# A change to a kernel

A Trainium2 kernel in Tile for eight cores. Each change is traced through the code before it is run; then its result is given, and at the end why.

## The inputs

From the reference program:

~~~python
D_MODEL = 2048
BATCH = 1
SEQ = 256
DEPTH = 1
S5_WIDTH = D_MODEL // 2
S5_GROUP = 16
S5_GROUPS = S5_WIDTH // S5_GROUP
S5_STATE = 64
S5_DT_MIN = 0.001
S5_DT_MAX = 0.1
DN_HEADS = 8
DN_DK = 128
DN_DV = 128
DN_QK_WIDTH = DN_HEADS * DN_DK
DN_V_WIDTH = DN_HEADS * DN_DV
DN_CONV = 4
DN_CHUNK = 64
DN_DT_MIN = 0.001
DN_DT_MAX = 0.1
FFN_DIM = 5632
FFN_CONV = 3
NORM_EPS = 1e-6
OFF_U = S5_WIDTH
OFF_QKV = OFF_U + 2 * DN_QK_WIDTH + DN_V_WIDTH
OFF_Z = OFF_QKV + DN_V_WIDTH
OFF_BETA = OFF_Z + DN_HEADS
OFF_ALPHA = OFF_BETA + DN_HEADS
OFF_GS = OFF_ALPHA + D_MODEL
N_IN = OFF_GS + D_MODEL
SPLITS = [OFF_U, OFF_QKV, OFF_Z, OFF_BETA, OFF_ALPHA, OFF_GS]
kernel_name = "hybrid_s5_gdn_convffn"
~~~

## The kernel

This version passes the check below. Parts that the changes do not touch are left out, as marked.

~~~python
import ml_dtypes
import numpy as np
# ... lines 3 to 8 stand in the diff
ALL = ("core_a", "core_b", "hbm")
D, L, H = 2048, 256, 8
OFF_U, OFF_Q, OFF_K, OFF_V, OFF_Z = 0, 1024, 2048, 3072, 4096
OFF_B, OFF_A, OFF_GS, OFF_GD = 5120, 5128, 5136, 7184
FF, FC = 5632, 704
EPS = 1e-6
MAGIC = 12582912.0
TWO_PI = 6.283185307179586
C_ID, C_U, C_NEG, C_S1, C_S2, C_IOTA, C_M = 0, 128, 256, 384, 416, 424, 680
C_END = C_M + 7 * 128
# ... lines 19 to 28 stand in the diff
    "g5": (5, 9), "sg": (5, 6), "sb": (6, 6), "m1_": (6, 6), "m2_": (6, 6), "mg": (6, 7), "xw": (7, 8), "x2": (7, 9),
    "sq2": (7, 7), "s1": (7, 8), "xa": (5, 8), "r2c": (8, 8), "ac": (8, 9), "pay": (9, 9), "ot": (9, 9),
}
class Arena:
    def __init__(self, pool):
        self.pool, self.used = pool, []
    def tile(self, shape, dt, name):
        key = name
        while key and key not in LIFE:
            key = key[:-1]
        b, e = LIFE.get(key, (0, 9))
        n = 4 if dt == F32 else 2
        for d in shape[1:]:
            n *= d
        n = -(-n // 32) * 32
        off = 0
        for o, m, b2, e2 in sorted(self.used):
            if b <= e2 and b2 <= e and o < off + n and off < o + m:
                off = o + m
        self.used.append((off, n, b, e))
        return self.pool.tile(list(shape), dt, name=name, tag=name, offset=off)
def input_shard_spec():
    return {
        "s5_log_dt": (None, ALL),
        "s5_a_re": (None, ALL, None),
        "s5_a_im": (None, ALL, None),
        "s5_b_re": (None, ALL, None, None),
        "s5_b_im": (None, ALL, None, None),
        "s5_c_re": (None, ALL, None, None),
        "s5_c_im": (None, ALL, None, None),
        "s5_d": (None, ALL),
# ... lines 60 to 65 left out
        "ffn_norm_w": (None, ALL),
    }
def _table():
    t = np.zeros((128, C_END), np.float32)
    i = np.arange(128)
    t[:, C_ID:C_ID + 128] = np.eye(128)
    t[:, C_U:C_U + 128] = i[:, None] <= i[None, :]
    t[:, C_NEG:C_NEG + 128] = np.where(i[:, None] <= i[None, :], 0.0, -1e30)
    for s in range(128):
        for k in range(4):
            t[s, C_S1 + 8 * k + 2 * k + s // 64] = 1.0
        t[s, C_S2 + s // 16] = 1.0
    t[:, C_IOTA:C_IOTA + 256] = np.arange(256)[None, :]
    for j in range(7):
        same = (i[:, None] >> (j + 1)) == (i[None, :] >> (j + 1))
        t[:, C_M + 128 * j:C_M + 128 * (j + 1)] = same & ((i[None, :] >> j) & 1 == 1) & ((i[:, None] >> j) & 1 == 0)
    return t.astype(ml_dtypes.bfloat16)
def kernel(tc, ins, outs):
    nc = tc.nc
    V, S, T, G, SP = nc.vector, nc.scalar, nc.tensor, nc.gpsimd, nc.sync
# ... lines 86 to 97 stand in the diff
    pid_a = S.partition_id()
    pid_g = G.partition_id()
# ... lines 100 to 133 stand in the diff
    G.dma_start(out=fwb[:], in_=ins["final_norm_w"][:].partition_broadcast(128))
    def wload(name, src, off, n, stride):
        t = ap_.tile([128, 16, n], BF, name=name)
        SP.dma_start(out=t[:], in_=src[:, :, bass.ds(pid * stride + off, n)])
        return t
    wk = wload("wk", w_in, OFF_K, 128, 128)
    SP.dma_start(out=tab[:, C_M:C_END], in_=tsrc[:, C_M:C_END])
    wu = wload("wu", w_in, OFF_U, 128, 128)
    wq = wload("wq", w_in, OFF_Q, 128, 128)
    wv = wload("wv", w_in, OFF_V, 128, 128)
    wz = wload("wz", w_in, OFF_Z, 128, 128)
    wgs = wload("wgs", w_in, OFF_GS, 256, 256)
    wgd = wload("wgd", w_in, OFF_GD, 256, 256)
    wdn = ap_.tile([128, 8, 256], BF, name="wdn")
    SP.dma_start(out=wdn[:], in_=ins["dn_proj_w"][0].rearrange("(k p) c -> p k c", p=128))
    glu = ins["s5_glu_w"][0].rearrange("(k p) c -> p k c", p=128)
    wgb = ap_.tile([128, 8, 256], BF, name="wgb")
    SP.dma_start(out=wgb[:], in_=glu[:, :, bass.ds(pid * 256 + D, 256)])
    wga = ap_.tile([128, 8, 256], BF, name="wga")
    SP.dma_start(out=wga[:], in_=glu[:, :, bass.ds(pid * 256, 256)])
    wo = ap_.tile([128, 16, 256], BF, name="wo")
    SP.dma_start(out=wo[:], in_=ins["w_out"][0].rearrange("(k p) c -> p k c", p=128))
    xs = ap_.tile([128, 2, 256], BF, name="xs")
    SP.dma_start(out=xs[:], in_=xsrc[:, :, bass.ds(pid * 256, 256)])
    up = ins["ffn_up"][0].rearrange("(k p) c -> p k c", p=128)
    wu0a = wload("wu0a", up, 0, 256, FC)
    wu0v = wload("wu0v", up, FF, 256, FC)
    wu1a = wload("wu1a", up, 256, 448, FC)
# ... lines 162 to 242 stand in the diff
    ph = ap_.tile([128, 4, L], F32, name="ph")
    pt = ap_.tile([128, 4, L], F32, name="pt")
    for i in range(4):
# ... lines 246 to 270 stand in the diff
    bt = cp.tile([128, 2, 4, 16], F32, name="bt")
    G.tensor_tensor(bb[:, 0], bn[:, 0], crb, ALU.mult)
    G.tensor_tensor(bt[:, 0], bn[:, 1], cib, ALU.mult)
    G.tensor_tensor(bb[:, 0], bb[:, 0], bt[:, 0], ALU.subtract)
    G.tensor_tensor(bb[:, 1], bn[:, 1], crb, ALU.mult)
    G.tensor_tensor(bt[:, 1], bn[:, 0], cib, ALU.mult)
    G.tensor_tensor(bb[:, 1], bb[:, 1], bt[:, 1], ALU.add)
    bd = cp.tile([128, 2, 4, 128], BF, name="bd")
    m1 = tab[:, C_S1:C_S1 + 32].rearrange("q (i g) -> q i g", g=8)
# ... lines 280 to 286 stand in the diff
        for i in range(4):
            T.matmul(ps[:, i * 128:(i + 1) * 128], bd[:, r, i], ident, start=True, stop=True)
        S.copy(bT[:, r].rearrange("q i s -> q (i s)"), ps[:])
    cd = cp.tile([128, 2, 8, 64], BF, name="cd")
    cT = cp.tile([128, 3, 4, 128], BF, name="cT")
    m2 = tab[:, C_S2:C_S2 + 8].unsqueeze(2).broadcast_to([128, 8, 64])
    for r in range(2):
        G.tensor_tensor(cd[:, r], cn[:, r].unsqueeze(1).broadcast_to([128, 8, 64]), m2, ALU.mult)
        ps = psB()
        cdv = cd[:, r].rearrange("q (i g) p -> q i (g p)", g=2)
        for i in range(4):
            T.matmul(ps[:, i * 128:(i + 1) * 128], cdv[:, i], ident, start=True, stop=True)
        if r == 0:
            S.copy(cT[:, 0].rearrange("q i s -> q (i s)"), ps[:])
# ... lines 301 to 310 stand in the diff
        n = 128 if j < 5 else 64
# ... lines 312 to 317 stand in the diff
            T.matmul(p[:], w[:, k, off:off + 128], xT[:, k], start=k == 0, stop=k == 15)
        return p
    ps = psB([128, 2, 2])
# ... lines 321 to 401 stand in the diff
        for r in range(2):
            T.matmul(p[:, r], bT[:, r, i], ub[:], start=True, stop=True)
        S.copy(bu[:, :, i], p[:])
    def lmask(j):
        b = ap_.tile([128, 2, 128], BF, name="bj%d" % j)
        V.tensor_tensor(b[:], LTd, tab[:, C_M + 128 * j:C_M + 128 * (j + 1)].unsqueeze(1).broadcast_to([128, 2, 128]), ALU.mult)
        return b
    b0 = lmask(0)
    P = rp.tile([128, 2, 128], BF, name="Pm")
    V.tensor_tensor(P[:], ident.unsqueeze(1).broadcast_to([128, 2, 128]), b0[:], ALU.subtract)
    ps = psB([128, 2, 128])
    for b in range(2):
        T.matmul(ps[:, b], P[:, b], ident, start=True, stop=True)
    Tm = rp.tile([128, 2, 128], BF, name="Tm")
    S.copy(Tm[:], ps[:])
    for j in range(1, 7):
        bj = lmask(j)
        p1 = psB([128, 2, 128])
        for b in range(2):
            T.matmul(p1[:, b], bj[:, b], Tm[:, b], start=True, stop=True)
        Mn = rp.tile([128, 2, 128], BF, name="Mn")
        S.activation(Mn[:], p1[:], AF.Copy, scale=-1.0)
        p3 = psB([128, 2, 128])
        for b in range(2):
            T.matmul(p3[:, b], ident, P[:, b], start=True, stop=False)
            T.matmul(p3[:, b], Mn[:, b], P[:, b], start=False, stop=True)
        if j < 6:
            p2 = psB([128, 2, 128])
            for b in range(2):
                T.matmul(p2[:, b], ident, Tm[:, b], start=True, stop=False)
                T.matmul(p2[:, b], P[:, b], Mn[:, b], start=False, stop=True)
            Tn = rp.tile([128, 2, 128], BF, name="Tm")
            S.copy(Tn[:], p2[:])
            Tm = Tn
# ... lines 436 to 443 stand in the diff
    V.tensor_tensor(ta[:], cosT[:], bu[:, 0], ALU.mult)
    V.tensor_tensor(tb[:], sinT[:], bu[:, 1], ALU.mult)
    V.tensor_tensor(w_[:, 0], ta[:], tb[:], ALU.add)
    tcx = ap_.tile([128, 4, L], BF, name="tcx")
    td = ap_.tile([128, 4, L], BF, name="td")
    V.tensor_tensor(tcx[:], cosT[:], bu[:, 1], ALU.mult)
    V.tensor_tensor(td[:], sinT[:], bu[:, 0], ALU.mult)
    V.tensor_tensor(w_[:, 1], tcx[:], td[:], ALU.subtract)
# ... lines 452 to 458 stand in the diff
    V.tensor_tensor(p4[:, 1], sinT[:], zz[:, 1], ALU.mult)
    V.tensor_tensor(p4[:, 3], cosT[:], zz[:, 1], ALU.mult)
    py = psB([128, L])
    n = 0
    for s, m in ((0, 0), (2, 2), (1, 1), (3, 2)):
        for i in range(4):
            T.matmul(py[:], cT[:, m, i], p4[:, s, i], start=n == 0, stop=n == 15)
            n += 1
    yp = ap_.tile([128, L], F32, name="yp")
    V.scalar_tensor_tensor(yp[:], ub[:], s5d, py[:], ALU.mult, ALU.add)
    cv = conv("v", 2, wv)
    pv = psB([128, 2, 128])
    vb = ap_.tile([128, 2, 128], BF, name="vb")
# ... lines 472 to 478 stand in the diff
    V.tensor_copy(vn[:, 0], p[:])
    p = psB([128, 128])
    T.matmul(p[:], LT[:, 1], vn[:, 0], start=True, stop=True)
    r2 = ap_.tile([128, 128], BF, name="r2")
    V.tensor_tensor(r2[:], vb[:, 1], p[:], ALU.subtract)
# ... lines 484 to 507 stand in the diff
    gs5 = ap_.tile([128, 8, L], BF, name="gs5")
    g2 = [ap_.tile([128, 8, 2, 128], BF, name="g2_%d" % h) for h in range(2)]
    g3 = [ap_.tile([128, 8, 2, 128], BF, name="g3_%d" % h) for h in range(2)]
    g3s = [ap_.tile([8, 128], F32, name="g3s_%d" % h) for h in range(2)]
    PIECES = [(5,), (0, 1), (2, 3), (4,)]
    g4 = [[ap_.tile([128 if pc != (5,) else 64, 8, len(pc), 128], BF, name="g4_%d_%d" % (h, i))
           for i, pc in enumerate(PIECES)] for h in range(2)]
    g5 = [ap_.tile([128, 8, 129], F32, name="g5_%d" % h) for h in range(2)]
    shared = [gdn, gs5, *g2, *g3, *g3s, *g4[0], *g4[1], *g5]
    nsem = len(shared)
    with tc.collective(replica_groups=[list(range(8))], shared_outs=[s[:] for s in shared], sems=nsem) as cc:
        sems = iter(cc.sems)
        def gather(dst, src, pat):
            sem = next(sems)
            inc = cc.remote_dma_broadcast_einops(dst[:], src, remote_sem=sem, repeat=pat)
            cc.wait_inc(sem, inc, acquire=[dst[:]])
        gather(gs5, ys5[:], "R p f -> S p R f")
        gather(gdn, ydn[:], "R p f -> S p R f")
        sg = []
        for name, w in (("gs", wgs), ("gd", wgd)):
# ... lines 528 to 536 stand in the diff
        for j in range(5):
            t = ap_.tile([128, 8, 256], BF, name="wd%d" % j)
            SP.dma_start(out=t[:], in_=down[j * 128:(j + 1) * 128])
            wd.append(t)
        wdh = ap_.tile([64, 8, 256], BF, name="wdh")
        SP.dma_start(out=wdh[:], in_=down[640:704])
        x2b = []
        for h in range(2):
            tk = slice(h * 128, (h + 1) * 128)
            pb = psA([128, 2, 128])
            pa = psA([128, 2, 128])
            pd = psA([128, 2, 128])
            for w, pdst, src in ((wgb, pb, gs5), (wga, pa, gs5), (wdn, pd, gdn)):
                for dt in range(2):
                    for k in range(8):
# ... lines 552 to 561 stand in the diff
            V.tensor_tensor(mg[:], m1_[:], m2_[:], ALU.add)
            gather(g2[h], mg[:], "R p d f -> S p R d f")
        for h in range(2):
            px = psA([128, 2, 128])
            for dt in range(2):
                T.matmul(px[:, dt], xs[:, h, dt * 128:(dt + 1) * 128], ident, start=True, stop=False)
                for k in range(16):
                    T.matmul(px[:, dt], wo[:, k, dt * 128:(dt + 1) * 128], g2[h][:, k // 2, k % 2], start=False, stop=k == 15)
            xw = ap_.tile([128, 2, 128], BF, name="xw%d" % h)
            V.tensor_tensor(xw[:], px[:], ffnw.unsqueeze(2).broadcast_to([128, 2, 128]), ALU.mult)
            gather(g3[h], xw[:], "R p d f -> S p R d f")
            x2 = ap_.tile([128, 2, 128], BF, name="x2_%d" % h)
            S.copy(x2[:], px[:])
            x2b.append(x2)
            sq = ap_.tile([128, 2, 128], BF, name="sq2_%d" % h)
# ... lines 577 to 583 stand in the diff
        xa = [[ap_.tile([128 if j < 5 else 64, 2 + L], BF, name="xa%d_%d" % (s, j)) for j in range(6)] for s in range(2)]
        for s in range(2):
            for j in range(6):
# ... lines 587 to 596 stand in the diff
                for q, j in enumerate(pc):
                    res = []
                    for s in range(2):
                        w, off = ((wu0a, wu0v)[s], j * 128) if j < 2 else ((wu1a, wu1v)[s], (j - 2) * 128)
                        if j == 5:
                            off = 384
                        p = psA([n, 128])
                        for k in range(16):
                            T.matmul(p[:], w[:, k, off:off + n], g3[h][:, k // 2, k % 2], start=k == 0, stop=k == 15)
                        x_ = xa[s][j]
                        o = 2 + h * 128
                        V.tensor_tensor(x_[:, o:o + 128], p[:], r2c[0:n], ALU.mult)
                        y = rp.tile([n, 128], F32, name="fy%d" % s)
                        S.activation(y[:], x_[:, o:o + 128], AF.Copy, scale=fcw[0:n, j, 4 + s:5 + s])
                        V.scalar_tensor_tensor(y[:], x_[:, o - 1:o + 127], fcw[0:n, j, 2 + s:3 + s], y[:], ALU.mult, ALU.add)
                        V.scalar_tensor_tensor(y[:], x_[:, o - 2:o + 126], fcw[0:n, j, s:1 + s], y[:], ALU.mult, ALU.add)
                        res.append(y)
                    sa = rp.tile([n, 128], F32, name="sa")
                    S.activation(sa[:], res[0][:], AF.Silu)
# ... lines 616 to 618 left out
        for h in range(2):
            pf = psA([128, 256])
            for dt in range(2):
                T.matmul(pf[:, dt * 128:(dt + 1) * 128], x2b[h][:, dt], ident, start=dt == 0, stop=False, skip_group_check=True)
# ... lines 623 to 631 left out
            S.activation(jk[:], pf[:], AF.Square, accum_out=py_[:, 128:129])
            V.tensor_tensor(py_[:, 0:128].bitcast(BF), pf[:], fwb[:], ALU.mult)
            gather(g5[h], py_[:], "R p f -> S p R f")
        for h in range(2):
            sf = ap_.tile([128, 1], F32, name="sf%d" % h)
            V.tensor_reduce(sf[:], g5[h][:, :, 128:129].rearrange("q r o -> q (r o)"), AX.X, ALU.add)
            rsq(sf[:], sf[:], 1.0 / D, EPS)
            ot = ap_.tile([128, 8, 256], BF, name="ot%d" % h)
            S.activation(ot[:, 0:3], g5[h][:].bitcast(BF)[:, 0:3, 0:256], AF.Copy, scale=sf[:, 0:1])
            V.tensor_scalar(ot[:, 3:8], g5[h][:].bitcast(BF)[:, 3:8, 0:256], sf[:, 0:1], None, ALU.mult)
            SP.dma_start(out=outs[0][0, h * 128:(h + 1) * 128, :], in_=ot[:].rearrange("q r c -> q (r c)"))
~~~

## The check

Each version is built for the chip and then run in the instruction-level simulator with its race detector on. The run must end, and the outputs must be finite and agree with the reference within bounds. A version can fail by a data race, a semaphore race, a deadlock, NaN or inf, wrong values, a read of memory that it has not written, or a refusal by the build. The simulator fills memory that was never written with NaN and refuses most reads of bytes that still belong to an earlier tile. Tile gives a tile its slot at its first write; tiles of one tag take their slots in the order in which the code first writes them, while other ready work may be reordered; a deadlock over slots is found when the kernel is built. The race detector takes semaphore waits and drains, with what follows from them, as order. Queue order serves between TensorE's matmuls and transposes, except in the row-tile case below; on another engine it does not order a compute instruction's write after an earlier compute instruction's read, whatever the distance. It also counts as data races, when nothing orders them, two engines on one PSUM bank and 32-partition quadrant, reads included; two matmuls from different row tiles of one tiling mode into one bank and quadrant; and two Pool instructions in which different Q7 cores both read or both write the same 16 partitions, the cores being counted from each operand's start partition. A wait on an engine's compute instruction covers its earlier compute instructions. Most reads of SBUF or PSUM bytes last written under another tensor's name are refused, padding included.

## Change 1, to the kernel above

~~~diff
--- before.py
+++ after.py
@@ -3,6 +3,7 @@
 from concourse import bass, mybir
 BF = mybir.dt.bfloat16
 F32 = mybir.dt.float32
+I32 = mybir.dt.int32
 ALU = mybir.AluOpType
 AF = mybir.ActivationFunctionType
 AX = mybir.AxisListType
@@ -19,10 +20,10 @@
 LIFE = {
     "wk": (0, 1), "wu": (0, 2), "wq": (0, 3), "wv": (0, 4), "wz": (0, 4), "wgs": (0, 5), "wgd": (0, 5),
     "wdn": (0, 6), "wgb": (0, 6), "wga": (0, 6), "wo": (0, 7), "wab": (0, 1), "wu0": (0, 8), "wu1": (0, 8), "wd": (6, 9), "wdh": (7, 9),
-    "xt": (0, 0), "junk": (0, 0), "rbc": (0, 5), "dg": (0, 0), "xT": (0, 5), "xp": (0, 4), "xs": (0, 7),
-    "cosT": (1, 4), "sinT": (1, 4), "ph": (1, 1), "pt": (1, 1), "gb": (1, 1), "dd": (1, 4), "dl": (1, 2), "beta": (1, 4),
+    "xt": (0, 0), "junk": (0, 0), "rbc": (0, 5), "dg": (8, 8), "xn": (0, 0), "hck": (1, 1), "hcq": (2, 2), "hcv": (3, 3), "os_": (4, 4), "beta": (0, 9), "rs": (0, 9), "xT": (0, 5), "xp": (0, 4), "xs": (0, 7),
+    "cosT": (1, 4), "sinT": (1, 4), "ph": (1, 1), "pt": (1, 1), "gb": (1, 1), "dd": (1, 4), "dl": (1, 2),
     "LT": (1, 4), "AT": (1, 4), "ub": (1, 4), "bu": (1, 2), "bj": (1, 3), "w_": (2, 3), "ta": (2, 2), "tb": (2, 2),
-    "tcx": (2, 2), "td": (2, 2), "zz": (3, 4), "p4": (4, 4), "cvk": (1, 2), "cvq": (2, 3), "cvv": (3, 4),
+    "tcx": (2, 2), "td": (2, 2), "zz": (3, 4), "p4": (4, 4), "cvk": (1, 3), "cvq": (2, 3), "cvv": (3, 4),
     "sqk": (1, 2), "sqq": (2, 3), "rnk": (1, 2), "rnq": (2, 3), "nnk": (1, 3), "nnq": (2, 3),
     "yp": (4, 5), "vb": (4, 4), "vn": (4, 4), "r2": (4, 4), "zx": (4, 4), "so": (4, 4), "oz": (4, 4), "ro": (4, 4),
     "ydn": (4, 6), "ys5": (4, 6), "gdn": (3, 6), "gs5": (3, 6), "g2": (3, 7), "g3": (5, 8), "g3s": (3, 8), "g4": (5, 9),
@@ -86,12 +87,12 @@
     cpool = tc.sbuf_pool(name="const", bufs=1)
     apool = tc.sbuf_pool(name="act", bufs=1)
     rpool = tc.sbuf_pool(name="rot", bufs=2)
-    ppool = tc.psum_pool(name="psum", bufs=4)
+    ppool = tc.psum_pool(name="psum", bufs=5)
     with cpool as cp, apool as act, rpool as rp, ppool as pp:
         _body(tc, ins, outs, nc, V, S, T, G, SP, cp, Arena(act), rp, pp)
 def _body(tc, ins, outs, nc, V, S, T, G, SP, cp, ap_, rp, pp):
     def psA(shape=(128, 512), dt=F32):
-        return pp.tile(list(shape), dt, tag="A", name="psa")
+        return pp.tile(list(shape), dt, tag="A", name="psa", bufs=3)
     def psB(shape=(128, 512), dt=F32):
         return pp.tile(list(shape), dt, tag="B", name="psb")
     pid = SP.partition_id()
@@ -100,34 +101,35 @@
     w_in = ins["w_in"][0].rearrange("(k p) c -> p k c", p=128)
     xt = ap_.tile([128, 2, D], BF, name="xt")
     xsrc = ins["x"][0].rearrange("(t p) d -> p t d", p=128)
-    for hf in range(2):
-        for t in range(2):
+    for t in range(2):
+        for hf in range(2):
             SP.dma_start(out=xt[:, t, hf * 1024:(hf + 1) * 1024], in_=xsrc[:, t, hf * 1024:(hf + 1) * 1024])
     tab = cp.tile([128, C_END], BF, name="tab")
     tsrc = nc.inline_tensor(_table(), name="const_table")
+    bn = cp.tile([128, 2, 4, 16], BF, name="bn")
+    SP.dma_start(out=bn[:, 0], in_=ins["s5_b_re"][0].rearrange("(i g) p h -> (g p) i h", g=2))
+    SP.dma_start(out=bn[:, 1], in_=ins["s5_b_im"][0].rearrange("(i g) p h -> (g p) i h", g=2))
+    cn = cp.tile([128, 2, 64], BF, name="cn")
+    SP.dma_start(out=cn[:, 0], in_=ins["s5_c_re"][0].rearrange("g h p -> (g h) p"))
+    SP.dma_start(out=cn[:, 1], in_=ins["s5_c_im"][0].rearrange("g h p -> (g h) p"))
+    vr = cp.tile([64, 128], BF, name="vr")
     S.dma_start(out=tab[:, 0:C_M], in_=tsrc[:, 0:C_M])
-    vr = cp.tile([64, 128], BF, name="vr")
     S.dma_start(out=vr[0:16, :], in_=ins["mix_norm_w"][0].rearrange("(r c) -> r c", c=128))
+    S.dma_start(out=vr[20:24, :].rearrange("i (g p) -> i g p", g=2),
+                in_=ins["s5_log_dt"][0].rearrange("(i g o) -> i g o", g=2, o=1).broadcast_to([4, 2, 64]))
+    S.dma_start(out=vr[16:20, :], in_=ins["s5_a_im"][0].rearrange("(i g) p -> i (g p)", g=2))
+    S.dma_start(out=vr[24:28, :], in_=ins["s5_a_re"][0].rearrange("(i g) p -> i (g p)", g=2))
+    S.dma_start(out=vr[28:40, :], in_=ins["dn_conv_w"][0].rearrange("t (s c) -> (t s) c", s=3)[:, bass.ds(pid_a * 128, 128)])
     wab = ap_.tile([128, 16, 2], BF, name="wab")
     G.dma_start(out=wab[:, :, 0:1], in_=w_in[:, :, bass.ds(pid_g + OFF_B, 1)])
     G.dma_start(out=wab[:, :, 1:2], in_=w_in[:, :, bass.ds(pid_g + OFF_A, 1)])
-    S.dma_start(out=vr[18:30, :], in_=ins["dn_conv_w"][0].rearrange("t (s c) -> (t s) c", s=3)[:, bass.ds(pid_a * 128, 128)])
-    S.dma_start(out=vr[32:36, :], in_=ins["s5_a_re"][0].rearrange("(i g) p -> i (g p)", g=2))
-    S.dma_start(out=vr[36:40, :], in_=ins["s5_a_im"][0].rearrange("(i g) p -> i (g p)", g=2))
-    G.dma_start(out=vr[40:44, :].rearrange("i (g p) -> i g p", g=2),
-                in_=ins["s5_log_dt"][0].rearrange("(i g o) -> i g o", g=2, o=1).broadcast_to([4, 2, 64]))
     ab = cp.tile([128, 2], BF, name="ab")
     G.dma_start(out=ab[:, 0:1], in_=ins["dn_a_log"][:].partition_broadcast(128).rearrange("q a b -> q (a b)"))
     G.dma_start(out=ab[:, 1:2], in_=ins["dn_dt_bias"][:].partition_broadcast(128).rearrange("q a b -> q (a b)"))
-    S.dma_start(out=vr[16:18, :], in_=ins["ffn_norm_w"][0].rearrange("(r c) -> r c", c=128))
-    S.dma_start(out=vr[30:31, :], in_=ins["s5_d"][:])
-    S.dma_start(out=vr[31:32, :], in_=ins["dn_norm_w"][:])
-    bn = cp.tile([128, 2, 4, 16], BF, name="bn")
-    G.dma_start(out=bn[:, 0], in_=ins["s5_b_re"][0].rearrange("(i g) p h -> (g p) i h", g=2))
-    G.dma_start(out=bn[:, 1], in_=ins["s5_b_im"][0].rearrange("(i g) p h -> (g p) i h", g=2))
-    cn = cp.tile([128, 2, 64], BF, name="cn")
-    G.dma_start(out=cn[:, 0], in_=ins["s5_c_re"][0].rearrange("g h p -> (g h) p"))
-    G.dma_start(out=cn[:, 1], in_=ins["s5_c_im"][0].rearrange("g h p -> (g h) p"))
+    vq = cp.tile([4, 128], BF, name="vq")
+    G.dma_start(out=vq[0:2, :], in_=ins["ffn_norm_w"][0].rearrange("(r c) -> r c", c=128))
+    G.dma_start(out=vq[2:3, :], in_=ins["s5_d"][:])
+    G.dma_start(out=vq[3:4, :], in_=ins["dn_norm_w"][:])
     fr = cp.tile([6, FC], BF, name="fr")
     G.dma_start(out=fr[:], in_=ins["ffn_conv_w"][0].rearrange("t (s c) -> (t s) c", s=2)[:, bass.ds(pid_g * FC, FC)])
     fwb = cp.tile([128, 256], BF, name="fwb")
@@ -162,81 +164,95 @@
     wu1v = wload("wu1v", up, FF + 256, 448, FC)
     ident = tab[:, C_ID:C_ID + 128]
     onesf = cp.tile([128, 128], F32, name="onesf")
-    G.memset(onesf[:], 1.0)
-    on_q = cp.tile([128, 128], BF, name="on_q")
-    G.memset(on_q[:], 128.0)
-    on_k = cp.tile([128, 128], BF, name="on_k")
-    G.memset(on_k[:], 1.0)
-    on_o = cp.tile([128, 128], BF, name="on_o")
-    G.memset(on_o[:], 1.0 / 128)
-    on_8 = cp.tile([8, 128], F32, name="on_8")
-    G.memset(on_8[:], 1.0 / D)
-    epst = cp.tile([128, 2], F32, name="epst")
-    G.memset(epst[:, 0:1], EPS)
-    G.memset(epst[:, 1:2], 128 * EPS)
+    V.memset(onesf[:], 1.0)
+    warm = cp.tile([128, 1], F32, name="warm")
+    S.activation(warm[:, 0:1], onesf[:, 0:1], AF.Exp)
+    on_b = cp.tile([128, 1], BF, name="on_b")
+    V.memset(on_b[:], 1.0)
+    on_8 = cp.tile([8, 1], F32, name="on_8")
+    V.memset(on_8[:], 1.0)
     def rsq(out, x, scale, eps):
-        n = out.shape[0]
-        S.activation(out, x, AF.Ln, scale=scale, bias=epst[0:n, 0:1] if eps == EPS else epst[0:n, 1:2])
-        S.activation(out, out, AF.Exp, scale=-0.5)
+        n, f = out.shape[0], out.shape[1]
+        nm = "rs%d" % len(rs_n)
+        rs_n.append(nm)
+        v = cp.tile([n, 4, f], F32, name=nm)
+        V.tensor_scalar(v[:, 0], x, scale, eps, ALU.mult, ALU.add)
+        y = v[:, 1]
+        V.tensor_scalar(v[:, 2].bitcast(I32), v[:, 0].bitcast(I32), 1, None, ALU.logical_shift_right)
+        V.tensor_scalar(y.bitcast(I32), v[:, 2].bitcast(I32), -1.0, float(0x5F3759DF), ALU.mult, ALU.add)
+        for it in range(2):
+            V.tensor_tensor(v[:, 2], y, y, ALU.mult)
+            V.scalar_tensor_tensor(v[:, 2], v[:, 2], -0.5, v[:, 0], ALU.mult, ALU.mult)
+            o = out if it == 1 else v[:, 3]
+            V.scalar_tensor_tensor(o, v[:, 2], 1.5, y, ALU.add, ALU.mult)
+            y = o
+    rs_n = []
     xp = {}
     for s in "qkv":
         xp[s] = ap_.tile([128, 3 + L], BF, name="xp" + s)
         G.memset(xp[s][:, 0:3], 0.0)
     uf = cp.tile([128, 128], F32, name="uf")
     G.tensor_copy(uf[:], tab[:, C_U:C_U + 128])
-    vc = cp.tile([128, 44], F32, name="vc")
-    ps = psB([128, 44])
-    T.matmul(ps[:], vr[0:44, :], tab[0:44, C_ID:C_ID + 44], start=True, stop=True)
-    S.copy(vc[:], ps[:])
-    mixw, ffnw = vc[:, 0:16], vc[:, 16:18]
-    cw = vc[:, 18:30]
-    s5d, dnw = vc[:, 30:31], vc[:, 31:32]
-    lr, li, ldt = vc[:, 32:36], vc[:, 36:40], vc[:, 40:44]
     xT = ap_.tile([128, 16, L], BF, name="xT")
-    for k in range(16):
-        ps = psA([128, L])
-        for t in range(2):
-            T.matmul(ps[:, t * 128:(t + 1) * 128], xt[:, t, k * 128:(k + 1) * 128], ident, start=True, stop=True)
-        if k % 2:
-            S.activation(xT[:, k], ps[:], AF.Copy, scale=mixw[:, k:k + 1])
-        else:
-            V.tensor_scalar(xT[:, k], ps[:], mixw[:, k:k + 1], None, ALU.mult)
     ssx = ap_.tile([128, 2, 2], F32, name="ssx")
-    for hf in range(2):
-        for t in range(2):
+    rcol = ap_.tile([128, 2], F32, name="rcol")
+    vc = cp.tile([128, 40], F32, name="vc")
+    ps = psB([128, 40])
+    T.matmul(ps[:], vr[0:40, :], tab[0:40, C_ID:C_ID + 40], start=True, stop=True)
+    V.tensor_copy(vc[:], ps[:])
+    mixw = vc[:, 0:16]
+    li, ldt, lr, cw = vc[:, 16:20], vc[:, 20:24], vc[:, 24:28], vc[:, 28:40]
+    xn = ap_.tile([128, 2, D], BF, name="xn")
+    for t in range(2):
+        for hf in range(2):
             junk = ap_.tile([128, 1024], BF, name="junk%d%d" % (t, hf))
             src = xt[:, t, hf * 1024:(hf + 1) * 1024]
-            if t == 0:
+            if hf == 1:
                 S.activation(junk[:], src, AF.Square, accum_out=ssx[:, t, hf:hf + 1])
             else:
                 V.scalar_tensor_tensor(junk[:], src, 1.0, src, ALU.mult, ALU.mult, accum_out=ssx[:, t, hf:hf + 1])
-    rcol = ap_.tile([128, 2], F32, name="rcol")
-    V.tensor_tensor(rcol[:], ssx[:, :, 0], ssx[:, :, 1], ALU.add)
-    rsq(rcol[:], rcol[:], 1.0 / D, EPS)
-    rbc = ap_.tile([128, L], F32, name="rbc")
-    dg = ap_.tile([128, 2, 128], F32, name="dg")
-    ps = psB([128, L])
-    for t in range(2):
-        V.tensor_scalar(dg[:, t], ident, rcol[:, t:t + 1], None, ALU.mult)
-        T.matmul(ps[:, t * 128:(t + 1) * 128], onesf[:], dg[:, t], start=True, stop=True)
-    V.tensor_copy(rbc[:], ps[:])
+        V.tensor_tensor(rcol[:, t:t + 1], ssx[:, t, 0:1], ssx[:, t, 1:2], ALU.add)
+        rsq(rcol[:, t:t + 1], rcol[:, t:t + 1], 1.0 / D, EPS)
+        V.tensor_scalar(xn[:, t], xt[:, t], rcol[:, t:t + 1], None, ALU.mult)
+        for k4 in range(4):
+            ps = psA([128, 4, 128])
+            for q in range(4):
+                k = 4 * k4 + q
+                T.matmul(ps[:, q], xn[:, t, k * 128:(k + 1) * 128], ident, start=True, stop=True)
+            dst = xT[:, 4 * k4:4 * k4 + 4, t * 128:(t + 1) * 128]
+            if k4 == 1 or (k4 == 3 and t == 0):
+                for q in range(4):
+                    k = 4 * k4 + q
+                    S.activation(xT[:, k, t * 128:(t + 1) * 128], ps[:, q], AF.Copy, scale=mixw[:, k:k + 1])
+            else:
+                V.tensor_tensor(dst, ps[:], mixw[:, 4 * k4:4 * k4 + 4].unsqueeze(2).broadcast_to([128, 4, 128]), ALU.mult)
+    dcw = cp.tile([128, 3, 4, 128], BF, name="dcw")
+    for s in (1, 0, 2):
+        for k in range(4):
+            V.tensor_scalar(dcw[:, s, k], ident, cw[:, 3 * k + s:3 * k + s + 1], None, ALU.mult)
     def sm(name, n=4):
         return cp.tile([128, n], F32, name=name)
-    dt_, lrd, mag, th, fc, fs, cs, sn = [sm("s5_%d" % i) for i in range(8)]
+    dt_, lrd, th, fc, fs, cs, sn = [sm("s5_%d" % i) for i in range(7)]
+    em = sm("em", 5)
+    mag = em[:, 0:4]
     S.activation(dt_[:], ldt, AF.Exp)
-    G.tensor_tensor(lrd[:], lr, dt_[:], ALU.mult)
-    S.activation(mag[:], lrd[:], AF.Exp)
-    G.tensor_tensor(th[:], li, dt_[:], ALU.mult)
-    G.tensor_scalar(th[:], th[:], 1.0 / TWO_PI, None, ALU.mult)
+    V.scalar_tensor_tensor(th[:], li, 1.0 / TWO_PI, dt_[:], ALU.mult, ALU.mult)
+    V.tensor_tensor(lrd[:], lr, dt_[:], ALU.mult)
+    rt = sm("rt")
     def frac(eng, out, x, tmp):
         eng.tensor_scalar(tmp, x, MAGIC, MAGIC, ALU.add, ALU.subtract)
         eng.tensor_tensor(out, x, tmp, ALU.subtract)
-    rt = sm("rt")
-    frac(G, fs[:], th[:], rt[:])
-    G.tensor_scalar(fc[:], fs[:], 0.25, None, ALU.add)
-    frac(G, fc[:], fc[:], rt[:])
+    frac(V, fs[:], th[:], rt[:])
+    S.activation(mag, lrd[:], AF.Exp)
+    ea = em[:, 4:5]
+    S.activation(ea, ab[:, 0:1], AF.Exp)
+    warm2 = sm("warm2", 5)
+    S.activation(warm2[:], em[:], AF.Silu)
+    half_pi = cp.tile([128, 1], F32, name="half_pi")
+    G.memset(half_pi[:], TWO_PI / 4)
     S.activation(sn[:], fs[:], AF.Sin, scale=TWO_PI)
-    S.activation(cs[:], fc[:], AF.Sin, scale=TWO_PI)
+    S.activation(fc[:], fs[:], AF.Abs)
+    S.activation(cs[:], fc[:], AF.Sin, scale=-TWO_PI, bias=half_pi[:, 0:1])
     iota = tab[:, C_IOTA:C_IOTA + 256]
     cosT = ap_.tile([128, 4, L], BF, name="cosT")
     sinT = ap_.tile([128, 4, L], BF, name="sinT")
@@ -246,25 +262,24 @@
         V.tensor_scalar(ph[:, i], iota, fs[:, i:i + 1], None, ALU.mult)
     frac(V, ph[:], ph[:], pt[:])
     S.activation(sinT[:], ph[:], AF.Sin, scale=TWO_PI)
-    V.tensor_scalar(ph[:], ph[:], 0.25, None, ALU.add)
-    frac(V, ph[:], ph[:], pt[:])
-    S.activation(cosT[:], ph[:], AF.Sin, scale=TWO_PI)
+    S.activation(pt[:], ph[:], AF.Abs)
+    S.activation(cosT[:], pt[:], AF.Sin, scale=-TWO_PI, bias=half_pi[:, 0:1])
     nr, ni, den, t1, cr, ci = [sm("s5c_%d" % i) for i in range(6)]
-    G.tensor_tensor(nr[:], mag[:], cs[:], ALU.mult)
-    G.tensor_scalar(nr[:], nr[:], 1.0, None, ALU.subtract)
-    G.tensor_tensor(ni[:], mag[:], sn[:], ALU.mult)
-    G.tensor_tensor(den[:], lr, lr, ALU.mult)
-    G.tensor_tensor(t1[:], li, li, ALU.mult)
-    G.tensor_tensor(den[:], den[:], t1[:], ALU.add)
+    V.tensor_tensor(nr[:], mag, cs[:], ALU.mult)
+    V.tensor_scalar(nr[:], nr[:], 1.0, None, ALU.subtract)
+    V.tensor_tensor(ni[:], mag, sn[:], ALU.mult)
+    V.tensor_tensor(den[:], lr, lr, ALU.mult)
+    V.tensor_tensor(t1[:], li, li, ALU.mult)
+    V.tensor_tensor(den[:], den[:], t1[:], ALU.add)
     V.reciprocal(den[:], den[:])
-    G.tensor_tensor(cr[:], nr[:], lr, ALU.mult)
-    G.tensor_tensor(t1[:], ni[:], li, ALU.mult)
-    G.tensor_tensor(cr[:], cr[:], t1[:], ALU.add)
-    G.tensor_tensor(cr[:], cr[:], den[:], ALU.mult)
-    G.tensor_tensor(ci[:], ni[:], lr, ALU.mult)
-    G.tensor_tensor(t1[:], nr[:], li, ALU.mult)
-    G.tensor_tensor(ci[:], ci[:], t1[:], ALU.subtract)
-    G.tensor_tensor(ci[:], ci[:], den[:], ALU.mult)
+    V.tensor_tensor(cr[:], nr[:], lr, ALU.mult)
+    V.tensor_tensor(t1[:], ni[:], li, ALU.mult)
+    V.tensor_tensor(cr[:], cr[:], t1[:], ALU.add)
+    V.tensor_tensor(cr[:], cr[:], den[:], ALU.mult)
+    V.tensor_tensor(ci[:], ni[:], lr, ALU.mult)
+    V.tensor_tensor(t1[:], nr[:], li, ALU.mult)
+    V.tensor_tensor(ci[:], ci[:], t1[:], ALU.subtract)
+    V.tensor_tensor(ci[:], ci[:], den[:], ALU.mult)
     crb = cr[:].unsqueeze(2).broadcast_to([128, 4, 16])
     cib = ci[:].unsqueeze(2).broadcast_to([128, 4, 16])
     bb = cp.tile([128, 2, 4, 16], F32, name="bb")
@@ -280,7 +295,7 @@
     bT = cp.tile([128, 2, 4, 128], BF, name="bT")
     for r in range(2):
         for i in range(4):
-            V.tensor_tensor(bd[:, r, i].rearrange("q (g h) -> q g h", h=16),
+            (G, V)[r].tensor_tensor(bd[:, r, i].rearrange("q (g h) -> q g h", h=16),
                             bb[:, r, i].unsqueeze(1).broadcast_to([128, 8, 16]),
                             m1[:, i].unsqueeze(2).broadcast_to([128, 8, 16]), ALU.mult)
         ps = psB()
@@ -301,10 +316,6 @@
             S.activation(cT[:, 1].rearrange("q i s -> q (i s)"), ps[:], AF.Copy, scale=-1.0)
         else:
             S.activation(cT[:, 2].rearrange("q i s -> q (i s)"), ps[:], AF.Copy, scale=-1.0)
-    dcw = cp.tile([128, 3, 4, 128], BF, name="dcw")
-    for s in (1, 0, 2):
-        for k in range(4):
-            G.tensor_scalar(dcw[:, s, k], ident, cw[:, 3 * k + s:3 * k + s + 1], None, ALU.mult)
     fcw = cp.tile([128, 6, 6], F32, name="fcw")
     ps = psB([128, 6, 6])
     for j in range(6):
@@ -312,6 +323,12 @@
         T.matmul(ps[0:n, j], fr[:, j * 128:j * 128 + n], tab[0:6, C_ID:C_ID + 6], start=True, stop=True)
     S.copy(fcw[:, 0:5], ps[:, 0:5])
     S.copy(fcw[0:64, 5], ps[0:64, 5])
+    vd = cp.tile([128, 4], F32, name="vd")
+    ps = psB([128, 4])
+    T.matmul(ps[:], vq[:], tab[0:4, C_ID:C_ID + 4], start=True, stop=True)
+    S.copy(vd[:, 0:3], ps[:, 0:3])
+    S.activation(vd[:, 3:4], ps[:, 3:4], AF.Copy, scale=0.5)
+    ffnw, s5d, dnw = vd[:, 0:2], vd[:, 2:3], vd[:, 3:4]
     def proj(w, off=0):
         p = psA([128, L])
         for k in range(16):
@@ -321,81 +338,82 @@
     for t in range(2):
         for k in range(16):
             T.matmul(ps[:, t], xT[:, k, t * 128:(t + 1) * 128], wab[:, k], start=k == 0, stop=k == 15)
-    abx = ap_.tile([128, 2, 2], F32, name="abx")
-    V.tensor_tensor(abx[:], ps[:], rcol[:].unsqueeze(2).broadcast_to([128, 2, 2]), ALU.mult)
     beta = ap_.tile([128, 2], F32, name="beta")
-    S.activation(beta[:], abx[:, :, 0], AF.Exp, scale=-1.0)
-    V.tensor_scalar(beta[:], beta[:], 1.0, None, ALU.add)
-    V.reciprocal(beta[:], beta[:])
-    av, aa, g = [ap_.tile([128, 2], F32, name="av%d" % i) for i in range(3)]
-    ea = ap_.tile([128, 1], F32, name="ea")
-    S.activation(ea[:], ab[:, 0:1], AF.Exp)
-    V.tensor_scalar(av[:], abx[:, :, 1], ab[:, 1:2], None, ALU.add)
+    S.activation(beta[:], ps[:, :, 0], AF.Tanh, scale=0.5)
+    V.tensor_scalar(beta[:], beta[:], 0.5, 0.5, ALU.mult, ALU.add)
+    hbeta = ap_.tile([128, 2], F32, name="hbeta")
+    G.tensor_scalar(hbeta[:], beta[:], 0.5, None, ALU.mult)
+    av, aa, am, g = [ap_.tile([128, 2], F32, name="av%d" % i) for i in range(4)]
+    V.tensor_scalar(av[:], ps[:, :, 1], ab[:, 1:2], None, ALU.add)
     S.activation(aa[:], av[:], AF.Abs)
     S.activation(aa[:], aa[:], AF.Exp, scale=-1.0)
     S.activation(aa[:], aa[:], AF.Ln, bias=1.0)
-    V.tensor_scalar(av[:], av[:], 0.0, None, ALU.max)
-    V.tensor_tensor(g[:], av[:], aa[:], ALU.add)
-    V.tensor_scalar(g[:], g[:], ea[:, 0:1], -1.0, ALU.mult, ALU.mult)
+    V.tensor_scalar(am[:], av[:], 0.0, None, ALU.max)
+    V.tensor_tensor(g[:], am[:], aa[:], ALU.add)
+    V.tensor_scalar(g[:], g[:], ea, -1.0, ALU.mult, ALU.mult)
     gb = ap_.tile([128, 2, 2, 128], F32, name="gb")
     for t in range(2):
-        G.tensor_scalar(gb[:, 0, t], onesf[:], g[:, t:t + 1], None, ALU.mult)
-        G.tensor_scalar(gb[:, 1, t], onesf[:], beta[:, t:t + 1], None, ALU.mult)
-    idf = cp.tile([128, 128], F32, name="idf")
-    G.tensor_copy(idf[:], ident)
-    pgc = psB([128, 2, 2, 128])
-    T.matmul(pgc[:, 0, 0], gb[:, 0, 0], uf[:], start=True, stop=True)
-    T.matmul(pgc[:, 0, 1], gb[:, 0, 0], onesf[:], start=True, stop=False)
-    T.matmul(pgc[:, 0, 1], gb[:, 0, 1], uf[:], start=False, stop=True)
-    for t in range(2):
-        T.matmul(pgc[:, 1, t], gb[:, 1, t], idf[:], start=True, stop=True)
-    pcc = psB([128, 2])
+        V.tensor_scalar(gb[:, 0, t], onesf[:], g[:, t:t + 1], None, ALU.mult)
+    pgf = psB([128, 258])
+    pgc, pcc = pgf[:, 0:256].rearrange("q (t f) -> q t f", t=2), pgf[:, 256:258]
+    T.matmul(pgc[:, 0], gb[:, 0, 0], uf[:], start=True, stop=True)
+    T.matmul(pgc[:, 1], gb[:, 0, 0], onesf[:], start=True, stop=False)
+    T.matmul(pgc[:, 1], gb[:, 0, 1], uf[:], start=False, stop=True)
     T.matmul(pcc[:, 0:1], uf[:], g[:, 0:1], start=True, stop=True)
     T.matmul(pcc[:, 1:2], onesf[:], g[:, 0:1], start=True, stop=False)
     T.matmul(pcc[:, 1:2], uf[:], g[:, 1:2], start=False, stop=True)
     gcc = ap_.tile([128, 2], F32, name="gcc")
-    V.tensor_copy(gcc[:], pcc[:])
+    V.tensor_copy(gcc[:], pcc)
     dd = ap_.tile([128, 3, 128], F32, name="dd")
     mneg = tab[:, C_NEG:C_NEG + 128]
-    V.scalar_tensor_tensor(dd[:, 0], pgc[:, 0, 0], gcc[:, 0:1], mneg, ALU.subtract, ALU.add)
-    V.tensor_scalar(dd[:, 1], pgc[:, 0, 1], gcc[:, 0:1], None, ALU.subtract)
-    V.scalar_tensor_tensor(dd[:, 2], pgc[:, 0, 1], gcc[:, 1:2], mneg, ALU.subtract, ALU.add)
+    V.scalar_tensor_tensor(dd[:, 0], pgc[:, 0], gcc[:, 0:1], mneg, ALU.subtract, ALU.add)
+    V.tensor_scalar(dd[:, 1], pgc[:, 1], gcc[:, 0:1], None, ALU.subtract)
+    V.scalar_tensor_tensor(dd[:, 2], pgc[:, 1], gcc[:, 1:2], mneg, ALU.subtract, ALU.add)
     S.activation(dd[:], dd[:], AF.Exp)
-    dl = ap_.tile([128, 3, 128], F32, name="dl")
-    V.tensor_tensor(dl[:, 0], dd[:, 0], pgc[:, 1, 0], ALU.mult)
-    V.tensor_tensor(dl[:, 1:3], dd[:, 1:3], pgc[:, 1, 1].unsqueeze(1).broadcast_to([128, 2, 128]), ALU.mult)
     def conv(s, si, w):
         p = proj(w)
-        V.tensor_tensor(xp[s][:, 3:3 + L], p[:], rbc[:], ALU.mult)
+        S.copy(xp[s][:, 3:3 + L], p[:])
         c = psB([128, L])
         for k in range(4):
             T.matmul(c[:], dcw[:, si, k], xp[s][:, k:k + L], start=k == 0, stop=k == 3)
+        h = ap_.tile([128, L], F32, name="hc" + s)
+        S.activation(h[:], c[:], AF.Tanh, scale=0.5)
         o = ap_.tile([128, L], BF, name="cv" + s)
-        S.activation(o[:], c[:], AF.Silu)
+        V.scalar_tensor_tensor(o[:], h[:], 1.0, c[:], ALU.add, ALU.mult)
         return o
-    def l2(s, x, ones, eps):
+    def sumsq(s, x):
         sq = ap_.tile([128, L], BF, name="sq" + s)
         V.tensor_tensor(sq[:], x[:], x[:], ALU.mult)
-        p = psB([128, L])
-        T.matmul(p[:], ones[:], sq[:], start=True, stop=True)
-        r = ap_.tile([128, L], F32, name="rn" + s)
-        rsq(r[:], p[:], 1.0, eps)
-        n = ap_.tile([128, L], BF, name="nn" + s)
-        V.tensor_tensor(n[:], x[:], r[:], ALU.mult)
-        return n
-    kn = l2("k", conv("k", 1, wk), on_k, EPS)
-    def gram(rhs, dec, name):
+        p = psB([128, 2])
+        for t in range(2):
+            T.matmul(p[:, t:t + 1], sq[:, t * 128:(t + 1) * 128], on_b[:], start=True, stop=True)
+        return p
+    def gram(k, rhs):
         p = psB([128, 3, 128])
-        T.matmul(p[:, 0:2], kn[:, 0:128], rhs[:], start=True, stop=True)
-        T.matmul(p[:, 2], kn[:, 128:256], rhs[:, 128:256], start=True, stop=True)
-        o = ap_.tile([128, 3, 128], BF, name=name)
-        V.tensor_tensor(o[:], p[:], dec[:], ALU.mult)
-        return o
-    LT = gram(kn, dl, "LT")
+        T.matmul(p[:, 0:2], k[:, 0:128], rhs[:], start=True, stop=True)
+        T.matmul(p[:, 2], k[:, 128:256], rhs[:, 128:256], start=True, stop=True)
+        return p
+    k2 = conv("k", 1, wk)
+    rk = ap_.tile([128, 2], F32, name="rk")
+    rsq(rk[:], sumsq("k", k2)[:], 1.0, 4 * EPS)
+    gkk = gram(k2, k2)
+    bk = ap_.tile([128, 2], F32, name="bk")
+    V.tensor_tensor(bk[:], rk[:], beta[:], ALU.mult)
+    pbk = psB([128, 2, 128])
+    for t in range(2):
+        V.tensor_scalar(gb[:, 1, t], ident, bk[:, t:t + 1], None, ALU.mult)
+        T.matmul(pbk[:, t], onesf[:], gb[:, 1, t], start=True, stop=True)
+    V.tensor_scalar(dd[:, 0:2], dd[:, 0:2], rk[:, 0:1], None, ALU.mult)
+    V.tensor_scalar(dd[:, 2], dd[:, 2], rk[:, 1:2], None, ALU.mult)
+    dl = ap_.tile([128, 3, 128], F32, name="dl")
+    V.tensor_tensor(dl[:, 0], dd[:, 0], pbk[:, 0], ALU.mult)
+    V.tensor_tensor(dl[:, 1:3], dd[:, 1:3], pbk[:, 1].unsqueeze(1).broadcast_to([128, 2, 128]), ALU.mult)
+    LT = ap_.tile([128, 3, 128], BF, name="LT")
+    V.tensor_tensor(LT[:], gkk[:], dl[:], ALU.mult)
     LTd = LT[:, 0:3:2, :]
     pu = proj(wu)
     ub = ap_.tile([128, L], BF, name="ub")
-    V.tensor_tensor(ub[:], pu[:], rbc[:], ALU.mult)
+    S.copy(ub[:], pu[:])
     bu = ap_.tile([128, 2, 4, L], BF, name="bu")
     for i in range(4):
         p = psB([128, 2, L])
@@ -436,8 +454,13 @@
         Pn = rp.tile([128, 2, 128], BF, name="Pm")
         V.tensor_copy(Pn[:], p3[:])
         P = Pn
-    qn = l2("q", conv("q", 0, wq), on_q, 128 * EPS)
-    AT = gram(qn, dd, "AT")
+    q2 = conv("q", 0, wq)
+    rq, rqq = [ap_.tile([128, 2], F32, name="rq%d" % i) for i in range(2)]
+    rsq(rq[:], sumsq("q", q2)[:], 128.0, 4 * 128 * EPS)
+    V.tensor_tensor(rqq[:], rq[:], rq[:], ALU.mult)
+    gkq = gram(k2, q2)
+    AT = ap_.tile([128, 3, 128], BF, name="AT")
+    V.tensor_tensor(AT[:], gkq[:], dd[:], ALU.mult)
     w_ = ap_.tile([128, 2, 4, L], BF, name="w_")
     ta = ap_.tile([128, 4, L], BF, name="ta")
     tb = ap_.tile([128, 4, L], BF, name="tb")
@@ -452,7 +475,7 @@
     zz = ap_.tile([128, 2, 4, L], BF, name="zz")
     for r in range(2):
         for i in range(4):
-            V.tensor_tensor_scan(zz[:, r, i], mag[:, i:i + 1].broadcast_to([128, L]), w_[:, r, i], 0.0, ALU.mult, ALU.add)
+            V.tensor_tensor_scan(zz[:, r, i], em[:, i:i + 1].broadcast_to([128, L]), w_[:, r, i], 0.0, ALU.mult, ALU.add)
     p4 = ap_.tile([128, 4, 4, L], BF, name="p4")
     V.tensor_tensor(p4[:, 0], cosT[:], zz[:, 0], ALU.mult)
     V.tensor_tensor(p4[:, 2], sinT[:], zz[:, 0], ALU.mult)
@@ -472,7 +495,7 @@
     for t in range(2):
         T.matmul(pv[:, t], cv[:, t * 128:(t + 1) * 128], ident, start=True, stop=True)
     for t in range(2):
-        V.tensor_scalar(vb[:, t], pv[:, t], beta[:, t:t + 1], None, ALU.mult)
+        V.tensor_scalar(vb[:, t], pv[:, t], hbeta[:, t:t + 1], None, ALU.mult)
     vn = ap_.tile([128, 2, 128], BF, name="vn")
     p = psB([128, 128])
     T.matmul(p[:], P[:, 0], vb[:, 0], start=True, stop=True)
@@ -484,24 +507,28 @@
     p = psB([128, 128])
     T.matmul(p[:], P[:, 1], r2[:], start=True, stop=True)
     V.tensor_copy(vn[:, 1], p[:])
-    po = psB([128, L])
-    T.matmul(po[:, 0:128], vn[:, 0], AT[:, 0], start=True, stop=True)
-    T.matmul(po[:, 128:256], vn[:, 0], AT[:, 1], start=True, stop=False)
-    T.matmul(po[:, 128:256], vn[:, 1], AT[:, 2], start=False, stop=True)
+    po = psB([128, 2, 128])
+    T.matmul(po[:, 0], AT[:, 0], vn[:, 0], start=True, stop=True)
+    T.matmul(po[:, 1], AT[:, 1], vn[:, 0], start=True, stop=False)
+    T.matmul(po[:, 1], AT[:, 2], vn[:, 1], start=False, stop=True)
+    so = ap_.tile([128, 2, 128], BF, name="so")
+    sso, ro = [ap_.tile([128, 2], F32, name="ro%d" % i) for i in range(2)]
+    for t in range(2):
+        S.activation(so[:, t], po[:, t], AF.Square, accum_out=sso[:, t:t + 1])
+    V.tensor_tensor(sso[:], sso[:], rqq[:], ALU.mult)
+    rsq(ro[:], sso[:], 1.0 / 128, EPS)
+    V.tensor_tensor(ro[:], ro[:], rq[:], ALU.mult)
     pz = proj(wz)
     zx = ap_.tile([128, L], F32, name="zx")
-    V.tensor_tensor(zx[:], pz[:], rbc[:], ALU.mult)
-    S.activation(zx[:], zx[:], AF.Silu)
-    so = ap_.tile([128, L], BF, name="so")
-    S.activation(so[:], po[:], AF.Square)
-    oz = ap_.tile([128, L], F32, name="oz")
-    V.scalar_tensor_tensor(oz[:], po[:], dnw, zx[:], ALU.mult, ALU.mult)
-    p = psB([128, L])
-    T.matmul(p[:], on_o[:], so[:], start=True, stop=True)
-    ro = ap_.tile([128, L], F32, name="ro")
-    rsq(ro[:], p[:], 1.0, EPS)
+    S.activation(zx[:], pz[:], AF.Tanh, scale=0.5)
+    V.scalar_tensor_tensor(zx[:], zx[:], 1.0, pz[:], ALU.add, ALU.mult)
+    os_ = ap_.tile([128, 2, 128], BF, name="os_")
+    pt_ = psB([128, L])
+    for t in range(2):
+        V.tensor_scalar(os_[:, t], po[:, t], ro[:, t:t + 1], None, ALU.mult)
+        T.matmul(pt_[:, t * 128:(t + 1) * 128], os_[:, t], ident, start=True, stop=True)
     ydn = ap_.tile([128, L], BF, name="ydn")
-    V.tensor_tensor(ydn[:], oz[:], ro[:], ALU.mult)
+    V.scalar_tensor_tensor(ydn[:], pt_[:], dnw, zx[:], ALU.mult, ALU.mult)
     ys5 = ap_.tile([128, L], BF, name="ys5")
     S.activation(ys5[:], yp[:], AF.Gelu)
     gdn = ap_.tile([128, 8, L], BF, name="gdn")
@@ -528,9 +555,8 @@
             s = ap_.tile([128, 2, L], F32, name="sg" + name)
             for dt in range(2):
                 p = proj(w, dt * 128)
-                V.tensor_tensor(s[:, dt], p[:], rbc[:], ALU.mult)
-            S.activation(s[:], s[:], AF.Tanh, scale=0.5)
-            V.tensor_scalar(s[:], s[:], 0.5, 0.5, ALU.mult, ALU.add)
+                S.activation(s[:, dt], p[:], AF.Tanh, scale=0.5)
+            G.tensor_scalar(s[:], s[:], 0.25 if name == "gs" else 0.5, 0.25 if name == "gs" else 0.5, ALU.mult, ALU.add)
             sg.append(s)
         down = ins["ffn_down"][0].rearrange("(r f) c -> f r c", r=8)
         wd = []
@@ -552,10 +578,9 @@
                         T.matmul(pdst[:, dt], w[:, k, dt * 128:(dt + 1) * 128], src[:, k, tk], start=k == 0, stop=k == 7)
             sb = ap_.tile([128, 2, 128], F32, name="sb_%d" % h)
             S.activation(sb[:], pb[:], AF.Tanh, scale=0.5)
-            V.tensor_scalar(sb[:], sb[:], 0.5, 0.5, ALU.mult, ALU.add)
-            m1_ = ap_.tile([128, 2, 128], F32, name="m1__%d" % h)
-            V.tensor_tensor(m1_[:], sb[:], sg[0][:, :, tk], ALU.mult)
-            V.tensor_tensor(m1_[:], m1_[:], pa[:], ALU.mult)
+            m1_ = ap_.tile([128, 2, 128], F32, name="m1_%d" % h)
+            V.scalar_tensor_tensor(m1_[:], sb[:], 1.0, pa[:], ALU.add, ALU.mult)
+            V.tensor_tensor(m1_[:], m1_[:], sg[0][:, :, tk], ALU.mult)
             m2_ = ap_.tile([128, 2, 128], F32, name="m2__%d" % h)
             V.tensor_tensor(m2_[:], sg[1][:, :, tk], pd[:], ALU.mult)
             mg = ap_.tile([128, 2, 128], BF, name="mg%d" % h)
@@ -577,7 +602,7 @@
             S.activation(sq[:], px[:], AF.Square)
             pss = psB([1, 128])
             for dt in range(2):
-                T.matmul(pss[:], on_k[:, 0:1], sq[:, dt], start=dt == 0, stop=dt == 1)
+                T.matmul(pss[:], on_b[:], sq[:, dt], start=dt == 0, stop=dt == 1)
             s1 = ap_.tile([1, 128], F32, name="s1_%d" % h)
             V.tensor_copy(s1[:], pss[:])
             gather(g3s[h], s1[:], "R p f -> S (R p) f")
@@ -587,10 +612,16 @@
                 G.memset(xa[s][j][:, 0:2], 0.0)
         for h in range(2):
             tk = slice(h * 128, (h + 1) * 128)
+            pr = psB([128, 1])
+            T.matmul(pr[:], g3s[h][:], on_8[:], start=True, stop=True)
+            r2 = ap_.tile([128, 1], F32, name="z2s%d" % h)
+            rsq(r2[:], pr[:], 1.0 / D, EPS)
+            dg = ap_.tile([128, 128], F32, name="dg%d" % h)
+            V.tensor_scalar(dg[:], ident, r2[:, 0:1], None, ALU.mult)
             pr = psB([128, 128])
-            T.matmul(pr[:], on_8[:], g3s[h][:], start=True, stop=True)
+            T.matmul(pr[:], onesf[:], dg[:], start=True, stop=True)
             r2c = ap_.tile([128, 128], F32, name="r2c%d" % h)
-            rsq(r2c[:], pr[:], 1.0, EPS)
+            S.copy(r2c[:], pr[:])
             for pi, pc in enumerate(PIECES):
                 n = 64 if pc == (5,) else 128
                 ac = ap_.tile([n, len(pc), 128], BF, name="ac%d_%d" % (h, pi))
~~~

### Trace

1. Hunks, in order.
- `I32`. `LIFE` gains `xn`, `hck` (1,1), `hcq` (2,2), `hcv` (3,3), `os_`, `beta`, `rs`; `dg` becomes (8,8), `cvk` (1,3).
- PSUM pool `bufs=5`, tag A `bufs=3`.
- `vr` rows reordered to 40; `vq` new; DMAs change queues.
- `rsq` becomes an integer seed with two Newton steps on VectorE.
- x is normalised into `xn` before its transposes; `rbc` goes.
- `em` holds `mag` and `ea`; cosine comes from `Abs` and `half_pi`; small S5 arithmetic moves from `G` to `V`.
- `vd` holds `ffnw`, `s5d`, `dnw`.
- Beta by tanh; `pgf` merges `pgc` and `pcc`; convs return twice silu; norms become per-token `rk`, `rq`.
- The output goes token-major, then through `os_` and `pt_`.
- Gates use 0.25 or 0.5; `m1_`, `r2c` and `dg` are rewritten.

2. PSUM space. Tag A has 3 banks, B inherits 5: 8 × 2 KiB, the whole of PSUM. The largest tile, `psA([128, 4, 128])`, is 2048 B, one bank. Live A tiles peak at `pb`, `pa`, `pd`, first written in that order, three slots. For B, `gkk` stays through `pbk`; with the earlier `c` and sum that is four. Five slots cover it. `po` and `pt_` need two.

3. `vr` and `vc`. Rows: mix norm 0–15, a_im 16–19, log_dt 20–23, a_re 24–27, conv 28–39. The split `li, ldt, lr, cw = vc[:, 16:20], vc[:, 20:24], vc[:, 24:28], vc[:, 28:40]` matches each. The matmul reads `vr[0:40, :]`, all written. `vq[0:2]`, `[2:3]`, `[3:4]` fill four rows, read as `vq[:]`. The log_dt broadcast repeats only its source, and destination rows are each named once.

4. `rsq`. First trip: `v[:, 0]` = x·scale+eps, positive. A logical shift on `I32` is raw-bit and exact. The next line multiplies by -1 and adds 0x5F3759DF as int32; the Trainium skill's VectorE page states integers go through fp32, exact only below 2^24. At about 5e8 to 1.6e9 the rounding is at most about 64 units, a relative 1e-5 in the seed, removed by Newton. Iteration 0 writes `v[:, 3]`, iteration 1 writes `out`. `v[:, 0..3]` are all written before read, and `rs_n` is bound before the first call. With `out` aliasing `x`, x is read only in the first line.

5. Transposes. For t=0, k4=0, `ps[:, q]` receives `xn` blocks 0–3, and V scales by `mixw[:, 0:4]` broadcast. For k4=1 ScalarE does four copies. For t=1, k4=3, V handles k=12–15. Each bank has one reader engine. `xT` already carries `rcol`, so every dropped `rbc` multiplication is accounted for.

6. S5 part. `fs` lies in [-0.5, 0.5]; sine argument within ±π. Cosine is sin(π/2 − 2π|fs|), within ±π/2; `half_pi` is memset before it is read. `warm2` reads `em[:]`: columns 0–3 by `Exp` of `lrd`, column 4 by `ea`. The scan takes `em[:, i:i + 1]`, i<4, that is `mag`. `(G, V)[r]` gives Pool only SBUF operands, all starting at partition 0.

7. `pgf`. 258 fp32 columns, one bank. Groups run one after another, and each `start=True` clears bits, not data, so earlier finished columns survive. For `ps[:, :, 0]` by ScalarE and `ps[:, :, 1]` by VectorE: is that a bank collision? Tile serialises two engines on one bank within a tensor.

8. Delta algebra. `k2` = 2k and eps 4·EPS, so `k2*rk` is the old norm. `dd[:, 0:2]` rows belong to key tile 0, scaled by `rk[:, 0:1]`; `dd[:, 2]` by `rk[:, 1:2]`. `pbk` = ones·diag(`bk`) supplies the column factor. For q: scale 128 on 4Σq² with 4·128·EPS gives `rq`, applied after as `rqq` and `ro`. `hbeta` halves 2v. `po[:, 1]` sums `AT[:, 1]`ᵀvn0 and `AT[:, 2]`ᵀvn1, tokens on partitions, so `accum_out` sums over dv. `pt_` transposes back, and `dnw`·0.5 offsets the doubled `zx`. 0.25 in `gs` offsets `m1_`'s doubled sigmoid. All agree. No VectorE line takes two PSUM tensors.

9. Arena. Does `hcv` (3,3) meet a live tile? Conv v is written after `p4` (4,4) and `yp` (4,5). Bytes: `cosT` 0–2048, `sinT` 2048–4096, `ph` 4096–8192, `hcq` 4096–5120, `cvq` 5120–5632. `yp` (1024 B) passes `cosT` and `sinT` and lands on 4096–5120. `hcv` ignores `yp`, since 3 < 4, and also lands on 4096–5120. `yp` is later read by `S.activation(ys5[:], yp[:], AF.Gelu)`, after conv v in the code.

10. Following that overlap. A tile gets its slot at first write, so the Tanh into `hcv` must await the release of `yp`, which needs the Gelu. Is there a cycle? Gelu reads only `yp`, which needs `py`, `ub`, `s5d`; its output `ys5` falls at about 9024–9536 over `w_` and `wk`, whose readers precede. Nothing there depends on `hcv`, and other ready work may be reordered, so Gelu can go first. A bank B tile `c` waits meanwhile, but Gelu needs no new bank. No cycle appears, though the code's order is violated and a strictly in-order allocator would lock.

11. Other lives. `hck` sits on `junk` bytes, `hcq` on `ph`, both finished. `cvk` to 3 covers `gkq`. `gb` in phase 1 is finished by `pbk`, before `td` reuses it. `vb` takes `cvq` bytes after `gkq`. `m1_0` resolves to `m1_`; `dg0` to (8,8); `z2s`, `rk`, `rq` and `bk` default to whole life. Among these no further inversion is found.

12. FFN norm. `g3s[h]` (K=8) against `on_8` [8,1] gives a column; diag and `onesf` broadcast it; 1/D is moved into `rsq`. Shapes fit. Uses of removed constants in the left-out lines cannot be seen.

13. Weighing. The riskiest access is `hcv` over `yp`; the independence of the Gelu line closes it, leaving a build deadlock as the leading residual risk. The forecast is a pass.

Verdict before the run: it passes the check (chance of passing: 66 in 100).

### Result

The version passed the check.

## Why change 1 passed

A near version deadlocked:

~~~text
concourse.bass_interp.DeadlockException: Deadlock detected!
Tile r2s0_1285 (needed by I-1298, InstTensorScalarPtr from kernel.py::187) is waiting for a slot of tag 'r2s0' (without tag= or offset=, a tile's tag is its name) of pool 'act' (bufs=1); live tiles on the bytes of that tag's free slots: g3_1_927.
Tile psa_1403 (needed by I-1404, InstMatmult from kernel.py::634) is waiting for a slot of tag 'A' of pool 'psum' (bufs=4); all of that tag's slots are held by psa_1306, psa_1328, psa_1356, psa_1378.
If the tiles on a line above must be live at the same time, raise bufs= for their tag or give some of them another tag.
[cut]
~~~

From that version to this one (the hunks that bear on the fault; 10 others are left out):

~~~diff
--- before.py
+++ after.py
@@ -613,5 +615,5 @@
             pr = psB([128, 1])
             T.matmul(pr[:], g3s[h][:], on_8[:], start=True, stop=True)
-            r2 = ap_.tile([128, 1], F32, name="r2s%d" % h)
+            r2 = ap_.tile([128, 1], F32, name="z2s%d" % h)
             rsq(r2[:], pr[:], 1.0 / D, EPS)
             dg = ap_.tile([128, 128], F32, name="dg%d" % h)
~~~

The riskiest place is the name of the small FFN tile. `Arena.tile` cuts letters off a name until `LIFE` has it. `z2s0` falls to `z2s`, `z2`, `z`, none of them keys, so it gets `(0, 9)` and shares bytes with no earlier tile. That line keeps the version right.

The near version wrote `name="r2s%d"`. `r2s0` was cut to `r2`, whose life is `(4, 4)`, while `"g3": (5, 8)`; the arena saw no overlap and could give both the same bytes. The message says so: `r2s0_1285` waits for a slot, and the live tile is `g3_1_927`.

The cycle follows from the code. `r2s0` must be written before `r2c` for h=0 exists. Without `r2c` nothing evacuates the h=0 products, which likely are `psa_1306` to `psa_1378`; `psa_1403` waits behind them. `g3_1` is freed only after the h=1 matmuls, whose `psA` tiles come later in one tag's order. The rule, that a tile's first write waits for live tiles on its bytes, comes from the message. The tag A change from 4 to 3 slots does not remove this cycle; the rename does. The build found it, so nothing reaches a chip.

The trace in hindsight. Step 11 decided it, with "`z2s`, `rk`, `rq` and `bk` default to whole life": true and sufficient, but it never asked what the name `r2...` would have drawn, so the real risk was closed only in passing.

Step 11 is false in "`hck` sits on `junk` bytes". Behind `pt` (4096 B), `gb` (2048) and `dd` (1536) in the 8192 B of `xn`, 512 B remain; `hck` takes 1024, so half lies on `xn`. Both are finished, so nothing changes. Step 1 is false in counting `beta` among the keys that `LIFE` gains: the key was there with (1, 4) and is widened to (0, 9), which only keeps its bytes from being shared.

Step 13 named `hcv` over `yp` as riskiest; the overlap is real by recount, and the pass settles that it does not deadlock. Step 12 left uses of removed constants in the unprinted lines open; the pass settles those.

To carry over. When a tile is added to an arena that looks its lifetime up by name prefix, cut the new name down by hand to the key it hits, and compare that life with the tiles still live at its first write and with what must happen before they are released.
